# A change to a kernel

A Trainium2 kernel in raw Bass. Each change is traced through the code before it is run; then its result is given, and at the end why.

## The inputs

From the reference program:

~~~python
D_MODEL = 1024
BATCH = 1
SEQ = 256
DEPTH = 1
N_META = 16
CHUNK = 128
META_PAD = (-N_META) % CHUNK
RET_HEADS = 8
RET_DK = 64
RET_DV = 128
RET_QK_W = RET_HEADS * RET_DK
RET_V_W = RET_HEADS * RET_DV
MLA_HEADS = 8
MLA_Q_RANK = 384
MLA_KV_RANK = 256
MLA_NOPE = 64
MLA_ROPE = 32
MLA_DV = 64
MLA_QK = MLA_NOPE + MLA_ROPE
D_FF = ((-(-8 * D_MODEL // 3) + 255) // 256) * 256
ROPE_BASE = 10000.0
RMS_EPS = 1e-6
GN_EPS = 1e-5
SPLIT_SIZES = (RET_QK_W, RET_QK_W, RET_V_W, RET_V_W, MLA_Q_RANK, MLA_KV_RANK, MLA_ROPE, D_MODEL, D_MODEL)
SPLIT_IDX = tuple(int(s) for s in np.cumsum(SPLIT_SIZES)[:-1])
D_IN = int(sum(SPLIT_SIZES))
DEPTH_2 = 2
N_EVEN = (DEPTH_2 + 1) // 2
N_ODD = DEPTH_2 // 2
MIX_W = D_MODEL
A_WIDTH = MIX_W // 2
A_GROUPS = 8
A_GDIM = A_WIDTH // A_GROUPS
B_WIDTH = MIX_W // 2
B_HEADS = 8
B_HDIM = B_WIDTH // B_HEADS
QBLOCK = 128
C_HEADS = 4
C_V = MIX_W // C_HEADS
C_QK = C_V // 2
C_CHUNK = 128
CONV_W = 4
D_FF_2 = 4 * D_MODEL
EPS = 1e-6
def setup_inputs(seed=0):
    out = dict(first_inputs(seed))
    for name, value in second_inputs(seed + 1).items():
        if name != "x":
            out[name + "_2"] = value
    return out
def setup_inputs(seed=0):
    import zlib
    import numpy as np
    out = dict(_drawn_inputs(seed))
    spreads = {}
    factors = {'norm_mix_w': 2.985,
     'ret_gn_w': 6.405,
     'mla_q_norm_w': 8.0,
     'mla_kv_norm_w': 8.0,
     'norm_ffn_w': 3.245,
     'sg_ln_g_2': 3.972,
     'sg_ln_b_2': 8.0,
     'sb_q_norm_g_2': 5.48,
     'sb_k_norm_g_2': 5.459,
     'od_conv_b_2': 8.0,
     'od_i_b_2': 64.0,
     'od_out_norm_g_2': 3.643}
    for name, (base, spread) in spreads.items():
        noise = np.random.default_rng([zlib.crc32(name.encode()), seed]).standard_normal(out[name].shape)
        drawn = base * np.exp(spread * noise) if base else spread * noise
        out[name] = jnp.asarray(drawn.astype(out[name].dtype))
    for name, factor in factors.items():
        out[name] = (out[name] * factor).astype(out[name].dtype)
    return out
~~~

## The kernel

This version passes the check below. Parts that the changes do not touch are left out, as marked.

~~~python
from contextlib import ExitStack
import concourse.bass as bass
from concourse import mybir
F32 = mybir.dt.float32
F32R = mybir.dt.float32r
ALU = mybir.AluOpType
ACT = mybir.ActivationFunctionType
AX_X = mybir.AxisListType.X
P = 128
D = 1024
KT = D // P
S = 256
META = 16
L = S + META
HEADS = 8
D_FF, D_MLP = 2816, 4096
W_CHUNK = 2048
RING = 4
WARM = 10
AHEAD = 3
EPS, GN_EPS = 1e-6, 1e-5
MASKED = 1e30
KEY_BLOCKS = [(0, 128), (128, 128), (256, 16)]
LINE = 2 * S
REACH = S + P
COPIES = 32
QK_ORDER = (0, 2, 1, 3)
CONST_COLS = {}
# ... lines 29 to 35 stand in the diff
N_FREE = 3 * S
LATE_COLS = {}
_at = 0
for _name, _w in (("mask_strict", 384), ("mask_causal", 384), ("pick_head", 512)):
    LATE_COLS[_name] = (_at, _w)
    _at += _w
N_LATE = _at
PAR_COLS = {}
_at = 0
for _name, _w in (("norm_mix", 8), ("gn", 8), ("q_norm", 3), ("kv_norm", 2), ("ffn", 8), ("final", 8),
                  ("mix2", 16), ("mlp2", 16), ("conv_w", 32), ("conv_b", 8), ("on", 8), ("sb_q", 1),
                  ("sb_k", 1), ("sg_b", 8), ("decay_meta", 2), ("decay_line", 2), ("i_b", 4), ("f_b", 4)):
    PAR_COLS[_name] = (_at, _w)
    _at += _w
N_PAR = _at
REGION = {"f1": 3136, "f2": 2176, "f3": 2112, "f4": 2112, "f5": 2048, "f6": 2304}
class Lane:
    def __init__(self, engine, sems, step):
        self.engine, self.sems, self.step = engine, sems, step
        self.base, self.here, self.i, self.per = {}, {}, None, {}
# ... lines 56 to 58 left out
    def post(self, ins, name):
        ins.then_inc(self.sems[name], 1)
        self.here[name] = self.here.get(name, 0) + 1
        self.engine.wait_ge(self.sems[name], self.value(name))
    def run(self, ins):
        self.post(ins, self.step)
    def enter(self, i, per):
        self.flush()
        self.i, self.per = i, per
# ... lines 68 to 71 left out
        self.here, self.i, self.per = {}, None, {}
# ... lines 73 to 147 left out
def build(nc, w, params, consts, late, ln_gb, out):
# ... lines 149 to 156 left out
    with ExitStack() as ctx:
        def sb(name, shape, dt=F32):
            return ctx.enter_context(nc.sbuf_tensor(name, shape, dt))
        sems = Sems(lambda name: ctx.enter_context(nc.semaphore(name)))
# ... lines 161 to 169 left out
        r_all = sb("r_all", [P, 3, L])
# ... lines 171 to 173 left out
        proj = ctx.enter_context(nc.psum_tensor("proj", [P, 4, 512], F32))
        aux = ctx.enter_context(nc.psum_tensor("aux", [P, 4, 512], F32))
        def C(name):
            a, n = CONST_COLS[name]
            return cst[:, a:a + n]
# ... lines 179 to 195 left out
        def W(part, n, off, kt, cols):
            t = (whi, wlo)[part]
# ... lines 198 to 207 left out
        def bc(ap, n):
            return ap[:, None, :].to_broadcast([ap.shape[0], n, ap.shape[1]])
        eps, gn_eps, one = small[:, 0:1], small[:, 1:2], small[:, 2:3]
# ... lines 211 to 213 left out
        sums, inverse = small[:, 32:48], [small[:, 48 + 4 * e:52 + 4 * e] for e in range(2)]
# ... lines 215 to 230 left out
        low_sq = f("f4", 800, 3 * S + 2 * L)
        line, gamma = f("f6", 0, LINE)[0:8], f("f6", LINE, LINE)[0:8]
        rel_meta = f("f5", 0, S)
        sd = f("f6", 0, 2, 2, S)
        sd_meta = f("f6", 4 * S, 2, S)
        rows16 = f("f6", 2048, S)[0:16]
        d_sq = f("f2", 0, 8, S)
        free = cst[:, N_CONST:N_CONST + N_FREE]
        dec_pairs = [f("f6", 6 * S, 2, REACH), free.rearrange("p (a t) -> p a t", a=2), f("f1", 2304, 2, REACH)]
        def decays(h):
            ap = dec_pairs[h // 2 % 3][:, h % 2, :]
            return bass.AP(ap.tensor, ap.offset, [ap.ap[0], [P, 2], [1, S]])
        rg = f("f4", 0, 8, S)
        th_m = f("f5", 0, 8, S)
        q_all = f("f1", 0, 8, S)
        q_rope, q_turn, q_cos = f("f3", 0, 2, S), f("f3", 512, 2, S), f("f3", 1024, 2, S)
        k_all = f("f2", 0, 8, L)
        v_feat = f("f3", 0, 4, L)
# ... lines 249 to 256 stand in the diff
            return proj[:, 2:4, :] if h % 2 else aux[:, 0:2, :]
        ident_r, mask_r = v[:, 0, 4, 0:P], v[:, 0, 4, P:2 * P]
        def sb_z(a):
            return aux[:, 2 * (a % 2):2 * (a % 2) + 2, 0:384]
        gamma_rows = nc.dram_tensor("gamma_rows", [HEADS, COPIES, LINE], F32).ap()
        block = ctx.enter_context(nc.Block())
        FFN = dict(tag="ffn", n=D_FF // P, kt=1, k0=0)
        M0 = dict(tag="m0", n=D_MLP // 256, kt=2, k0=D_FF // P)
        M1 = dict(tag="m1", n=D_MLP // 256, kt=2, k0=D_FF // P + D_MLP // 256)
        loop_first = {d["tag"]: index[d["tag"] + "A0"] for d in (FFN, M0, M1)}
        loop_last = [index[f"{d['tag']}B{d['n'] - 1}"] for d in (FFN, M0, M1)]
        in_loop = set()
        for d in (FFN, M0, M1):
            in_loop |= set(range(loop_first[d["tag"]], loop_first[d["tag"]] + 2 * d["n"]))
        shared_turns = {index["rg0"]: ["low_norm"], index["gm3"]: ["rot"], index["uk"]: ["uk2"],
                        index["gr0"]: ["sp0"], index["gr1"]: ["sp1"], index["gr2"]: ["sp2", "sp3"], index["sv1"]: ["mixed", "ya_turn", "yb"]}
        kept_by_scalar = (index["uq0"], index["uq1"], index["uv"])
        turns_of_banks = []
# ... lines 275 to 283 left out
        def _(sp):
            def load(n, i=None):
# ... lines 286 to 288 left out
                for part in chunks[n]:
                    src, kt, width = part[:3]
                    c = None if len(part) < 4 else (part[3] if i is None else i * 2 + part[3])
                    dst = raw[:, n % RING, off:off + kt * width].rearrange("p (k n) -> p k n", k=kt)
                    for rows in ((0, P),) if n != in_halves else ((0, P // 2), (P // 2, P)):
                        rows = slice(*rows)
# ... lines 295 to 298 left out
            for half, x_sem, w_sem in ((0, "x_left", "first_left"), (1, "x_right", "raw_landed0")):
                c = slice(512 * half, 512 * half + 512)
# ... lines 301 to 341 left out
        def _(pe):
            mm = nc.tensor.matmul
            def split_mm(o, w_of, x_of, kt, first=True, last=True, skip=False, gate=None):
                ins = None
                for k in range(kt):
                    if gate:
                        gate(k)
                    for j, (a, b) in enumerate(((0, 0), (0, 1), (1, 0))):
                        ins = mm(o, w_of(a, k), x_of(b, k), start=first and k == 0 and j == 0,
                                 stop=last and k == kt - 1 and j == 2, skip_group_check=skip)
# ... lines 352 to 390 left out
            def square_pair(c, norm_no, tokens=S, second=False):
                pe.wait_ge(sems["sq_ready"], 4 * norm_no + c + 1)
                for k in (2 * c, 2 * c + 1):
                    weights = gains_and_eps[:, k:k + 1].to_broadcast([P, P]) if second else C("ones")
                    ins = mm(aux[:, 0, 0:tokens], weights, sq_of(tokens)[:, k, :], start=k == 0, stop=k == KT - 1,
                             skip_group_check=True)
                if c == 3:
                    ins.then_inc(sems["sumsq"], 1)
            def first_sums():
                for k in range(KT):
                    ins = mm(aux[:, 1, 0:S], C("ones"), sq_of(S)[:, k, :], start=k == 0, stop=k == KT - 1)
                ins.then_inc(sems["first_sums"], 1)
            def turn_norm(norm_no):
                pe.wait_ge(sems["rms_ready"], norm_no + 1)
                for b in range(2):
                    ins = mm(aux[:, 0, b:b + 1], r_all[0:1, 0, b * P:(b + 1) * P], C("ones")[0:1, 0:1], start=True, stop=True)
# ... lines 407 to 413 left out
            for k in range(KT):
# ... lines 415 to 418 left out
                for b, (t, m) in enumerate(KEY_BLOCKS):
                    ins = nc.tensor.transpose(turned(k)[:, t:t + m], x_tok[0:m, b, k * P:(k + 1) * P], C("ident")[0:m, 0:m])
# ... lines 421 to 442 left out
            for j in range(2):
                ins = mm(aux[:, j, :], C("rot_ret"), preq[:, 2 * j:2 * j + 2, :], start=True, stop=True)
# ... lines 445 to 449 left out
            for j in range(4):
                ins = mm(aux[:, j, 0:L], C("rot_ret"), prek[:, j, :], start=True, stop=True)
# ... lines 452 to 456 left out
            for b in range(2):
                for hh in range(2):
                    if b == hh == 0:
                        read_out("rv3")
                    for q in range(4):
                        ins = mm(aux[:, 2 * b + hh, q * P:(q + 1) * P], rv_feat[:, 4 * hh + q, META + b * P:META + (b + 1) * P],
                                 C("centre"), start=True, stop=True)
                    ins.then_inc(sems["rv_turned"], 1)
            pe.wait_ge(sems["rv_tok_ready"], 1)
            for h in range(HEADS):
                p0 = 32 * (h % 4)
                ins = mm(aux[p0:p0 + META, 0, (h // 4) * P:(h // 4 + 1) * P], rv_feat[:, h, 0:META], C("centre"), start=True, stop=True)
# ... lines 469 to 477 left out
            def ret_scores(a):
                for j in range(2):
                    t = META + P * (1 - j)
                    for e in range(2):
                        half = slice(64 * e, 64 * e + 64)
# ... lines 483 to 485 left out
            def ret_values(a):
                pe.wait_ge(sems["sd_ready"], 2 * a + 2)
                if a:
                    pe.wait_ge(sems["d_sq_ready"], 2 * a)
# ... lines 490 to 499 left out
            for h in range(HEADS):
# ... lines 501 to 505 left out
            mm(aux[0:96, 1, 0:L], C("rot_mla")[64:96, 0:96], akr[64:96, :], start=True, stop=True).then_inc(sems["kr_rotated"], 1)
            pe.wait_ge(sems["rv_tok_ready"], 5)
            ret_scores(0)
            for h in range(HEADS):
                def heads():
# ... lines 511 to 514 left out
                    if h % 2 == 0 and h + 2 < HEADS:
                        ret_scores(h // 2 + 1)
                project(f"rg{h}" if h < 4 else f"gm{h - 4}", t0=META, t=S, between=heads)
                if h == 0:
                    _, b = begin("low_norm")
                    pe.wait_ge(sems["low_sq_ready"], 1)
                    for j in range(3):
                        mm(proj[:, b, 0:S], C("ones"), low_sq[:, j * S:(j + 1) * S], start=j == 0, stop=j == 2)
                    for j in range(2):
                        ins = mm(proj[:, b + 1, 0:L], C("ones"), low_sq[:, 3 * S + j * L:3 * S + (j + 1) * L], start=j == 0, stop=j == 1)
# ... lines 525 to 537 left out
                n = index["uk"]
                for c in range(4):
                    if c % 2 == 0:
                        b = begin("uk2" if c else n)[1]
                    ins = split_mm(proj[:, b + c % 2, 0:L], lambda a, k: W(a, n, 0, 2, 512)[:, k, c * P:(c + 1) * P],
                                   lambda a, k: ckv_split(a, k), 2)
                    if c == 1:
                        ins.then_inc(sems["first_keys"], 1)
                finish(ins)
            def values(b, o):
                n = index["uv"]
                t, m = KEY_BLOCKS[b]
                return split_mm(o, lambda a, k: ckv_split(a, k)[:, t:t + m], lambda a, k: W(a, n, 0, 2, 512)[:, k, :], 2)
            pe.wait_ge(sems["low_done"], 1)
            pe.wait_ge(sems["d_sq_ready"], 7)
            for b in range(2):
                mm(aux[:, 1, b:b + 1], r_all[0:1, 1, b * P:(b + 1) * P], C("ones")[0:1, 0:1], start=True, stop=True)
            for b, (t, m) in enumerate(KEY_BLOCKS):
                ins = mm(aux[0:m, 1, 2 + b:3 + b], r_all[0:1, 2, t:t + m], C("ones")[0:1, 0:1], start=True, stop=True)
# ... lines 557 to 565 stand in the diff
            mm(proj[:, b, :], C("rot_mla"), q_rope, start=True, stop=True).then_inc(sems["q_mla_rotated"], 1)
            keys()
            def mla_scores(h):
                if h >= 2:
                    pe.wait_ge(sems["mla_exp"], h - 1)
                for b in range(2):
                    ins = mm(scores_of(h)[:, b, 0:L], q_all[0:96, h, b * P:(b + 1) * P], k_all[0:96, h, :], start=True, stop=True)
                ins.then_inc(sems["mla_scores"], 1)
            def mla_turn(h):
                pe.wait_ge(sems["mla_exp"], h + 1)
                if h:
                    pe.wait_ge(sems["pt_ready"], h)
                if h % 2 == 0 and h:
                    pe.wait_ge(sems["o_mla_ready"], h // 2)
                for j, (t, m) in enumerate(KEY_BLOCKS):
                    for b in range(2):
                        o = aux[:, 2, j * S + b * P:j * S + (b + 1) * P] if j < 2 else aux[0:m, 3, b * P:(b + 1) * P]
                        ins = nc.tensor.transpose(o, prob[:, h % 2, b, t:t + m], C("ident"))
                ins.then_inc(sems["prob_turned"], 1)
            def mla_values(a):
                pe.wait_ge(sems["pt_ready"], 2 * a + 2)
                pe.wait_ge(sems["inv_ready"], a + 1)
                for b in range(2):
                    for e in range(2):
                        inv = inverse[a % 2][:, 2 * e + b:2 * e + b + 1].to_broadcast([P, 64])
                        ins = mm(aux[64 * e:64 * e + 64, 2, b * P:(b + 1) * P], inv, C("ident"), start=True, stop=True)
# ... lines 592 to 595 left out
                        ins = mm(aux[64 * e:64 * e + 64, 3, S:2 * S], v_tok[0:m, j, 64 * h:64 * h + 64], pt[e][0:m, j, :],
                                 start=j == 0, stop=j == 2)
                ins.then_inc(sems["mla_out"], 1)
            def half_chunk(name, j):
                n = index[name]
                tokens, t0 = (u, META) if name[0] == "g" else (v, 0)
                if j == 0:
                    pe.wait_ge(sems["lo_ready"], n + 1)
                    pe.wait_ge(sems["proj_free"], max(order[n] - 1, order["uk2"] + 1))
                    if name == "gr0":
                        pe.wait_ge(sems["v_tok_ready"], 3)
                def rows_ready(k):
                    if k % 4 == 0:
                        pe.wait_ge(sems["y_ret_ready"], k // 4 + 1)
                ins = split_mm(proj[:, order[n] % 2, j * S:(j + 1) * S], lambda a, k: W(a, n, 0, KT, 256)[:, k, j * P:(j + 1) * P],
                               lambda a, k: tokens[:, a, k, t0:t0 + S], KT, gate=rows_ready if name == "ro0" and j == 0 else None)
                if j:
                    finish(ins)
            def spread_pair(i):
# ... lines 615 to 621 stand in the diff
            read_out("uk")
            pe.wait_ge(sems["q_mla_roped"], 1)
            mla_scores(0)
            pe.wait_ge(sems["q_mla_roped"], 2)
            mla_scores(1)
            pe.wait_ge(sems["lo_ready"], index["uv"] + 1)
            read_out("uk2")
            values(0, proj[:, 0, :])
            values(1, proj[:, 1, :]).then_inc(sems["v_rows"], 1)
            finish(values(2, aux[0:META, 2, :]))
            pe.wait_ge(sems["v_tok_ready"], 1)
            pe.wait_ge(sems["q_mla_roped"], 4)
            for a in range(4):
                first, second = f"gr{2 * a}" if a < 2 else f"ro{2 * a - 4}", f"gr{2 * a + 1}" if a < 2 else f"ro{2 * a - 3}"
                mla_turn(2 * a)
                if a < 3:
                    mla_scores(2 * a + 2)
                half_chunk(first, 0)
# ... lines 640 to 644 left out
                if a == 0:
                    pe.wait_ge(sems["gn_factor"], 1)
# ... lines 647 to 682 left out
            def hidden_layer(d, norm_no):
# ... lines 684 to 698 left out
                def down(n, k, i=None, first=False, last=False):
                    pe.wait_ge(sems["lo_ready"], at(lambda m: m + 1, n, i))
                    pe.wait_ge(sems["hidden_ready"], k0 + k + 1 if i is None else i * 2 + (k0 + k + 1))
                    for q in range(kt):
                        for j in range(8):
                            ins = None
                            for s, (a, b) in enumerate(((0, 0), (0, 1), (1, 0))):
                                ins = mm(aux[:, j // 2, (j % 2) * S:(j % 2 + 1) * S],
                                         W(a, n, 0, kt, D)[:, q, j * P:(j + 1) * P], v[:, b, 2 * (k % 2) + q, :],
                                         start=first and q == 0 and s == 0 and j % 2 == 0,
                                         stop=last and q == kt - 1 and s == 2, skip_group_check=True)
# ... lines 710 to 733 left out
            for g in range(8):
                ins = nc.tensor.transpose(aux[:, 2 + g // 4, (g % 4) * P:(g % 4 + 1) * P], f("f6", 0, 8, P)[:, g, :], C("ident"))
            ins.then_inc(sems["sg_turned"], 1)
            project_tokens("za2")
            for i in range(8):
# ... lines 739 to 742 left out
                ins = mm(aux[0:16, 0, 0:S], C("pick16")[:, 14 - 2 * i:30 - 2 * i], f("f2", 0, 8, S)[:, i, :], start=i == 0, stop=i == 7)
# ... lines 744 to 753 left out
            def sb_scores(a):
                if a >= 2:
                    pe.wait_ge(sems["sb_attn"], a - 1)
                for e in range(2):
                    p0, z = 64 * e, sb_z(a)[:, e]
                    mm(z[:, 0:S], sb_k[p0:p0 + 64, a, 0:P], sb_q[p0:p0 + 64, a, :], start=True, stop=False, skip_group_check=True)
                    mm(z[:, S:S + P], sb_k[p0:p0 + 64, a, P:S], sb_q[p0:p0 + 64, a, P:S], start=False, stop=False, skip_group_check=True)
                for e in range(2):
                    diagonal = sb_z(a)[:, e].rearrange("p (b t) -> p b t", b=3)[:, 0:3:2]
                    ins = mm(diagonal, ident_r, bc(mask_r, 2), start=False, stop=False, skip_group_check=True)
                ins.then_inc(sems["sb_scores"], 1)
            def sb_suffix(a):
                pe.wait_ge(sems["sb_soft"], a + 1)
                soft = f("f1", 768 * a, 2, 384)
                for e in range(2):
                    z = sb_z(a)[:, e]
                    mm(z[:, 0:384], C("neg_tri"), soft[:, e, :], start=False, stop=False, skip_group_check=True)
                    ins = mm(z[:, P:S], C("neg_ones"), soft[:, e, S:S + P], start=False, stop=True, skip_group_check=True)
                ins.then_inc(sems["sb_suffix"], 1)
            def sb_values(a):
# ... lines 774 to 776 left out
                for e in range(2):
                    h = 2 * a + e
                    o = proj[64 * e:64 * e + 64, bank, (a % 2) * S:(a % 2 + 1) * S]
                    mm(o[:, 0:S], sb_v[:, 0, 64 * h:64 * h + 64], attn[:, e, 0:S], start=True, stop=False, skip_group_check=True)
                    ins = mm(o[:, P:S], sb_v[:, 1, 64 * h:64 * h + 64], attn[:, e, S:S + P], start=False, stop=True,
                             skip_group_check=True)
# ... lines 783 to 806 left out
            for q in range(4):
                for j in range(2):
                    ins = nc.tensor.transpose(proj[:, b + q // 2, (q % 2) * S + j * P:(q % 2) * S + (j + 1) * P],
                                              vg[:, j, q * P:(q + 1) * P], C("ident"))
# ... lines 811 to 836 left out
            for j in range(2):
                for b in range(2):
                    ins = nc.tensor.transpose(aux[0:4, 1 + j, b * P:(b + 1) * P], gat[:, 8 * b + 4 * j:8 * b + 4 * j + 4], C("ident"))
# ... lines 840 to 843 left out
            for b in range(2):
                ins = nc.tensor.transpose(aux[:, 0, 4 * b:4 * b + 4], rows[0:4, 0, b * P:(b + 1) * P], C("ident")[0:4, 0:4])
# ... lines 846 to 848 left out
            for h in range(4):
                pick = LC("pick_head")[0:4, h * P:(h + 1) * P]
                mm(aux[:, h, 0:S], pick, rows[0:4, 1, :], start=True, stop=True)
                ins = mm(aux[:, h, S:2 * S], pick, rows[0:4, 2, :], start=True, stop=True)
# ... lines 853 to 863 left out
            def o_values(h):
# ... lines 865 to 868 left out
                mm(aux[:, 2, 0:S], C("ones"), osd[:, 0:S], start=True, stop=False, skip_group_check=True)
                mm(aux[:, 2, P:S], C("ones"), osd[:, S:S + P], start=False, stop=True,
                   skip_group_check=True).then_inc(sems["o_den"], 1)
# ... lines 872 to 874 left out
                for j in range(2):
                    c = 256 * h + 128 * j
                    mm(aux[:, 3, j * S:(j + 1) * S], ov[:, 0, c:c + P], osd[:, 0:S], start=True, stop=False, skip_group_check=True)
                    ins = mm(aux[:, 3, j * S + P:(j + 1) * S], ov[:, 1, c:c + P], osd[:, S:S + P], start=False, stop=True,
                             skip_group_check=True)
                ins.then_inc(sems["o_num"], 1)
            def o_sum(h):
                pe.wait_ge(sems["o_squares"], h + 1)
                for j in range(2):
                    ins = mm(aux[:, h % 2, 0:S], C("ones"), osq[:, 2 * h + j, :], start=j == 0, stop=j == 1)
# ... lines 885 to 912 left out
            for k in range(KT):
                if k % 2 == 0:
                    pe.wait_ge(sems["final_ready"], k // 2 + 1)
                for b in range(2):
                    bank = proj[:, 2 * b + k // 4, :]
                    ins = nc.tensor.transpose(bank[:, (k % 4) * P:(k % 4 + 1) * P], x2[:, k, b * P:(b + 1) * P], C("ident"))
# ... lines 919 to 921 left out
        def _(eng):
# ... lines 923 to 940 left out
            def root(src, dst, scale, eps_ap, name):
                A.post(act(dst, src, ACT.Sqrt, bias=eps_ap, scale=scale), name)
            def table_for(func):
                A.run(act(small[:, 17:18], one, func))
# ... lines 945 to 949 left out
            table_for(ACT.Sqrt)
            eng.wait_ge(sems["par_in"], 16)
            def scaled(k):
                eng.wait_ge(sems["x_turned"], k + 1)
                A.post(act(u[:, 0, k, :], turned(k), ACT.Copy, scale=V("norm_mix", k)), "u_hi")
# ... lines 955 to 969 left out
            root(aux[:, 0, 0:L], r_all[:, 0, :], 1.0 / D, eps, "root_ready")
# ... lines 971 to 974 left out
            for name in ("rq0", "rq1", "rk0", "rk1", "rv0", "rv1", "rv2", "rv3", "c0", "c1", "c2"):
# ... lines 976 to 978 left out
                if name == "rv0":
                    eng.wait_ge(sems["gamma_arg"], 1)
                    A.post(act(gamma, gamma, ACT.Exp), "gamma_ready")
                    nc.scalar.dma_start(gamma_rows, gamma[:, None, :].to_broadcast([HEADS, COPIES, LINE])).then_inc(sems["gamma_out"], 16)
                    for g in range(2):
                        A.post(act(sd_meta[:, g, :], rel_meta, ACT.Exp, scale=lg_meta[:, g:g + 1]), "dec_meta")
# ... lines 985 to 990 left out
            def low_norm(b):
                eng.wait_ge(sems["low_sumsq"], 1)
                root(proj[:, b, 0:S], r_all[:, 1, 0:S], 1.0 / 384, eps, "root_ready")
                root(proj[:, b + 1, 0:L], r_all[:, 2, :], 1.0 / 256, eps, "root_ready")
                for j in range(3):
                    A.post(act(v[:, 0, j, :], acq[:, j, :], ACT.Copy, scale=V("q_norm", j)), "low_hi")
                for j in range(2):
                    A.post(act(ckv_split(0, j), ackv[:, j, :], ACT.Copy, scale=V("kv_norm", j)), "low_hi")
            def ret_squares(h):
                eng.wait_ge(sems["y_ret_part"], h + 1)
                A.post(act(d_sq[:, h, :], aux[:, 2 * (h % 2) + 1, 0:S], ACT.Square), "d_sq_ready")
            for h in range(HEADS):
# ... lines 1003 to 1014 left out
                if h < 4:
                    eng.wait_ge(sems["gate_scaled"], h + 1)
                    A.post(act(proj[:, b:b + 2, 0:S], rg[:, 2 * h:2 * h + 2, :], ACT.Tanh, scale=0.5), "gate_tanh")
                    if h == 0:
                        table_for(ACT.Sqrt)
                else:
                    read_out(name)
                    t = th_m[:, 2 * (h - 4):2 * (h - 4) + 2, :]
                    A.post(act(t, t, ACT.Tanh, scale=0.5), "gate_tanh")
            def gate(j):
                read_out(f"gr{j}")
                t = yr[:, 2 * j:2 * j + 2, :]
                A.post(act(t, t, ACT.Tanh, scale=0.5), "gate_tanh")
            def mla_exp(h):
# ... lines 1029 to 1031 left out
                for b in range(2):
                    ins = act(prob[:, h % 2, b, :], scores_of(h)[:, b, 0:L], ACT.Exp, bias=nb[h % 2][:, b:b + 1], scale=rq_tok[:, b:b + 1],
# ... lines 1034 to 1037 left out
            def y_ret_hi(e):
                eng.wait_ge(sems["chunk_used"], index["uv"] + 1)
                read_out("sp3" if e else "sp1")
                heads = slice(4 * e, 4 * e + 4)
                A.post(act(v[:, 0, heads, :], rg[:, heads], ACT.Copy, scale=0.5), "y_ret_hi")
# ... lines 1043 to 1045 left out
            def y_mla_hi(a):
                eng.wait_ge(sems["chunk_used"], index["gr3"] + 1)
                eng.wait_ge(sems["o_mla_ready"], a + 1)
                A.post(act(u[:, 0, a, META:L], o_mla(a), ACT.Copy), "y_mla_hi")
            def query_part(j):
                n = index[f"uq{j}"]
                eng.wait_ge(sems["chunk_used"], n + 1)
                pb = 2 * j
                A.run(act(q_rope[:, j, :], proj[:, pb + 1, 0:S], ACT.Copy))
                for e in range(2):
                    half = slice(64 * e, 64 * e + 64)
                    ins = act(q_pairs[0:64, e, 2 * j:2 * j + 2, :], proj[half, pb, :].rearrange("p (a t) -> p a t", a=2), ACT.Copy)
                    if e == 0:
                        A.run(ins)
                A.post(ins, "q_kept")
            q_pairs = q_all.rearrange("p (a e) t -> p e a t", e=2)
            pump(index["uq0"])
            query_part(0)
            query_part(1)
# ... lines 1065 to 1071 stand in the diff
            eng.wait_ge(sems["low_tok"], 1)
            eng.wait_ge(sems["chunk_used"], index["uv"] + 1)
            A.post(act(v_tok[0:META, 2, :], aux[0:META, 2, :], ACT.Copy, scale=low_tok[0:META, 2:3]), "v_tok_ready")
            for b in range(2):
                ins = act(v_tok[:, b, :], proj[:, b, :], ACT.Copy, scale=low_tok[:, b:b + 1])
                A.post(ins, "v_tok_ready")
            mla_exp(1)
            for a in range(4):
                first, second = index["gr0"] + 2 * a, index["gr0"] + 2 * a + 1
                pump(first - 1)
                if a < 3:
                    mla_exp(2 * a + 2)
                    mla_exp(2 * a + 3)
                if a < 2:
                    gate(2 * a)
                mla_factor(a)
                if a == 1:
                    y_ret_hi(1)
                pump(second - 1)
# ... lines 1091 to 1101 left out
            for j in range(4):
                eng.wait_ge(sems["merged"], j + 1)
                A.post(act(v[:, 0, 2 * j:2 * j + 2, :], yr[:, 2 * j:2 * j + 2], ACT.Copy, scale=0.5), "merged_hi")
# ... lines 1105 to 1107 left out
            def norm(source, gain, norm_no, eps_ap=eps):
                for c in range(4):
                    if isinstance(source, str):
                        if c == 3:
                            table_for(ACT.Sqrt)
# ... lines 1113 to 1117 left out
                    for k in (2 * c, 2 * c + 1):
                        A.post(act(u[:, 0, k, META:L], x2[:, k, :], ACT.Copy, scale=gain(k)), "u_hi")
# ... lines 1120 to 1124 left out
                root(aux[:, 0, 0:S], r_all[:, 0, 0:S], 1.0 / D, eps_ap, "root_ready")
            def hidden_layer(d):
                tag, n_h, k0 = d["tag"], d["n"], d["k0"]
                g = loop_first[tag]
                def step(n, k, i=None):
# ... lines 1130 to 1139 left out
                    if tag == "ffn":
                        eng.wait_ge(sems["ffn_gate_scaled"], kk(1))
                        A.post(act(proj[:, 2 * (k % 2), 0:S], f("f1", 0, S), ACT.Tanh, scale=0.5), "ffn_gate_tanh")
# ... lines 1143 to 1165 left out
            table_for(ACT.Sqrt)
            norm(0, lambda k: both_gains[:, k:k + 1], 2, eps_ap=eps_sq)
            eng.wait_ge(sems["first_sums"], 1)
            root(aux[:, 1, 0:S], r_all[:, 1, 0:S], 1.0 / D, eps, "first_root")
# ... lines 1170 to 1176 left out
            A.post(act(rows16, aux[0:16, 0, 0:S], ACT.Sqrt, bias=eps[0:16], scale=1.0 / 64), "sb_root")
            table_for(ACT.Gelu_apprx_tanh)
            pump(index["za3"])
            def sb_exp_abs(a):
# ... lines 1181 to 1183 left out
                A.run(act(soft, soft, ACT.Exp, scale=-1.0))
            def sb_log(a):
                soft = f("f1", 768 * a, 2, 384)
                A.post(act(soft, soft, ACT.Ln, bias=one), "sb_log")
# ... lines 1188 to 1193 left out
            table_for(ACT.Sqrt)
# ... lines 1195 to 1198 left out
            A.post(act(stat[:, 4:6], stat[:, 2:4], ACT.Sqrt, bias=eps, scale=1.0 / 512), "vg_root")
# ... lines 1200 to 1238 left out
            A.run(act(ab, ab, ACT.Exp, scale=-1.0))
            A.post(act(ab, ab, ACT.Ln, bias=one), "gates_log")
            conv_out, th = f("f3", 0, 8, S), f("f2", 0, 8, S)
            ow_all, em_all = f("f6", 0, 1536), f("f1", 2072, 4, S)
            def conv_tanh(j):
                eng.wait_ge(sems["conv_ready"], j + 1)
                pair = slice(2 * QK_ORDER[j], 2 * QK_ORDER[j] + 2)
                A.post(act(th[:, pair, :], conv_out[:, pair, :], ACT.Tanh, scale=0.5), "conv_tanh")
            def conv_first(j):
                c = QK_ORDER[j]
                read_out(f"qk{c}")
                for k in (2 * c, 2 * c + 1):
                    A.post(act(conv_out[:, k, :], f("f1", 0, 8, S + 3)[:, k, 0:S], ACT.Identity, bias=V("conv_b", k), scale=V("conv_w", k)),
                           "conv_first")
            def weight_exps():
                eng.wait_ge(sems["o_spread"], 1)
                for h in range(4):
                    w = f("f6", 384 * h, 384)
                    A.run(act(w[:, 0:S], aux[:, h, 0:S], ACT.Relu, bias=neg_a[:, h:h + 1]))
                    A.run(act(w[:, S:384], aux[:, h, P:S], ACT.Relu, bias=neg_a[:, 4 + h:5 + h]))
                A.post(act(ow_all, ow_all, ACT.Exp, scale=-1.0), "ow_exp")
                A.post(act(em_all, aux[:, :, S:2 * S], ACT.Exp, scale=-1.0), "em_ready")
# ... lines 1261 to 1275 left out
            def o_squares(h):
                eng.wait_ge(sems["o_num"], h + 1)
                for k in (2 * h, 2 * h + 1):
                    A.run(act(f("f1", 0, 8, S)[:, k, :], aux[:, 3, (k % 2) * S:(k % 2 + 1) * S], ACT.Copy, scale=V("on", k)))
                A.post(act(f("f2", 0, 8, S)[:, 2 * h:2 * h + 2, :], aux[:, 3, :].rearrange("p (a t) -> p a t", a=2), ACT.Square), "o_squares")
            def o_root(h):
                eng.wait_ge(sems["o_mean"], h + 1)
                A.post(act(r_all[:, 2, 0:S], r_all[:, 2, 0:S], ACT.Sqrt), "o_root")
            def o_gate(h):
                read_out(f"og{h}")
                t = f("f4", 0, 8, S)[:, 2 * h:2 * h + 2, :]
                A.post(act(t, t, ACT.Tanh, scale=0.5), "gate_tanh")
            def y_hi(h):
                eng.wait_ge(sems["y_odd_val"], h + 1)
                A.post(act(v[:, 0, 2 * h:2 * h + 2, :], f("f1", 0, 8, S)[:, 2 * h:2 * h + 2, :], ACT.Copy, scale=0.5), "y_odd_hi")
# ... lines 1291 to 1294 left out
            table_for(ACT.Sqrt)
# ... lines 1296 to 1325 left out
        def _(eng):
            ve = nc.vector
# ... lines 1328 to 1330 left out
            def tt(o, a, b, op):
                return ve.tensor_tensor(o, a, b, op)
            def stt(o, a, s, b, op0, op1):
                return ve.scalar_tensor_tensor(out=o, in0=a, scalar=s, in1=b, op0=op0, op1=op1)
            def ts(o, a, s, op, s2=None, op2=None):
                return ve.tensor_scalar(o, a, s, s2, op) if op2 is None else ve.tensor_scalar(o, a, s, s2, op, op2)
            def split(n, i=None):
# ... lines 1338 to 1340 left out
                if n in query_chunks:
                    lo, src, hi = by_kind(wlo[:, s, 0:wd]), by_head(raw[:, s, 0:wd]), by_kind(hi32(whi[:, s, 0:wd]))
                    B.run(tt(lo[0], src[0], hi[0], ALU.subtract))
                    B.post(tt(lo[1], src[1], hi[1], ALU.subtract), "lo_ready")
                    return
                B.post(tt(wlo[:, s, 0:wd], raw[:, s, 0:wd], whi[:, s, 0:wd].bitcast(F32), ALU.subtract), "lo_ready")
# ... lines 1347 to 1358 left out
            def hi32(ap):
                return ap.bitcast(F32)
            B.run(ve.memset(eps, EPS))
            B.run(ve.memset(eps_sq, EPS * EPS))
            B.run(ve.memset(gn_eps, GN_EPS))
            B.post(ve.memset(one, 1.0), "small_ready")
            B.post(ve.memset(warm, 0.0), "warm_ready")
            def keep(k):
                B.post(ve.tensor_copy(x_all[:, k, :], turned(k)), "x_ready")
            def first_lo(k):
                eng.wait_ge(sems["u_hi"], k + 1)
                ins = stt(u[:, 1, k, :], turned(k), V("norm_mix", k), hi32(u[:, 0, k, :]), ALU.mult, ALU.subtract)
# ... lines 1371 to 1374 left out
            def lo_pair(c, gain, norm_no, x=x2, t0=META):
                for k in (2 * c, 2 * c + 1):
                    eng.wait_ge(sems["u_hi"], 8 * norm_no + k + 1)
                    ins = stt(u[:, 1, k, t0:L], x[:, k, :], gain(k), hi32(u[:, 0, k, t0:L]), ALU.mult, ALU.subtract)
# ... lines 1379 to 1389 left out
            B.post(tt(wlo[:, 0, 0:1024], raw[:, 0, 0:1024], hi32(whi[:, 0, 0:1024]), ALU.subtract), "first_left_lo")
# ... lines 1391 to 1395 left out
            B.post(tt(wlo[:, 0, 1024:2048], raw[:, 0, 1024:2048], hi32(whi[:, 0, 1024:2048]), ALU.subtract), "lo_ready")
# ... lines 1397 to 1406 left out
            r1 = r_all[:, 0, :]
            B.post(ve.reciprocal(r1, r1), "rms_ready")
# ... lines 1409 to 1416 left out
            B.run(tt(q_ret, rot, bc(C("sin_ret")[:, META:L], 4), ALU.mult))
            B.run(tt(preq, preq, bc(C("cos_ret")[:, META:L], 4), ALU.mult))
# ... lines 1419 to 1429 left out
            B.run(tt(k_ret, aux[:, :, 0:L], bc(C("sin_ret"), 4), ALU.mult))
            B.run(tt(prek, prek, bc(C("cos_ret"), 4), ALU.mult))
# ... lines 1432 to 1438 left out
            for j in range(4):
                eng.wait_ge(sems["rv_turned"], j + 1)
                B.post(ve.tensor_copy(rv_tok[:, j // 2, 512 * (j % 2):512 * (j % 2 + 1)], aux[:, j, :]), "rv_tok_ready")
            eng.wait_ge(sems["rv_turned"], 5)
            B.post(ve.tensor_copy(rv_meta, aux[:, 0, 0:S].rearrange("p (a t) -> p a t", a=2)), "rv_tok_ready")
# ... lines 1444 to 1451 left out
            B.run(tt(krr, aux[64:96, 1, 0:L], C("sin_mla")[64:96, :], ALU.mult))
            B.run(tt(akr[64:96, :], akr[64:96, :], C("cos_mla")[64:96, :], ALU.mult))
            B.post(tt(krr, krr, akr[64:96, :], ALU.add), "kr_roped")
            def low_norm():
                eng.wait_ge(sems["root_ready"], 3)
                freed(ve.reciprocal(r_all[:, 2, :], r_all[:, 2, :]))
            def low_lo():
                for j in range(3):
                    eng.wait_ge(sems["low_hi"], j + 1)
                    B.run(stt(v[:, 1, j, :], acq[:, j, :], V("q_norm", j), hi32(v[:, 0, j, :]), ALU.mult, ALU.subtract))
                for j in range(2):
                    eng.wait_ge(sems["low_hi"], j + 4)
                    ins = stt(ckv_split(1, j), ackv[:, j, :], V("kv_norm", j), hi32(ckv_split(0, j)), ALU.mult, ALU.subtract)
# ... lines 1465 to 1480 left out
            for h in range(HEADS):
# ... lines 1482 to 1497 left out
                if h % 2 == 0 and h + 2 < HEADS:
# ... lines 1499 to 1511 left out
            rkv = r_all[:, 2, :]
            k_pairs = k_all.rearrange("p (a e) t -> p e a t", e=2)
            eng.wait_ge(sems["low_turned"], 1)
            B.run(ve.tensor_copy(low_tok[0:META, 2:3], aux[0:META, 1, 4:5]))
            B.post(ve.tensor_copy(low_tok[:, 0:2], aux[:, 1, 2:4]), "low_tok")
            B.run(ve.reciprocal(rq_tok, aux[:, 1, 0:2]))
# ... lines 1518 to 1521 left out
            B.run(tt(q_cos, q_rope, bc(C("cos_mla")[:, META:L], 2), ALU.mult))
            eng.wait_ge(sems["q_mla_rotated"], 1)
            rotated = proj[:, 2 * (order["rot"] % 2), :].rearrange("p (a t) -> p a t", a=2)
            freed(tt(q_turn, rotated, bc(C("sin_mla")[:, META:L], 2), ALU.mult))
            q_quads = q_all.rearrange("p (j i) t -> p i j t", i=4)
            def rope_part(i):
                part = slice(32 * i, 32 * i + 32)
                B.post(tt(q_quads[64:96, i], q_turn[part], q_cos[part], ALU.add), "q_mla_roped")
            def mla_max(h):
                eng.wait_ge(sems["mla_scores"], h + 1)
                B.run(ve.reduce_max(mx[h % 2], scores_of(h)[:, :, 0:L], AX_X))
                B.post(tt(nb[h % 2], mx[h % 2], neg_rq, ALU.mult), "neg_max")
            def mla_inverse(a):
                eng.wait_ge(sems["mla_exp"], 2 * a + 2)
                B.post(ve.reciprocal(inverse[a % 2], sums[:, 4 * a:4 * a + 4]), "inv_ready")
            def mla_keep(h):
                eng.wait_ge(sems["prob_turned"], h + 1)
                B.post(ve.tensor_copy(pt[h % 2].rearrange("p a t -> p (a t)"), aux[:, 2:4, :].rearrange("p a t -> p (a t)")[:, 0:3 * S]), "pt_ready")
# ... lines 1540 to 1552 left out
                freed(stt(y2, y2, 1.0, src, ALU.add, ALU.mult))
            def y_ret_part(i):
                eng.wait_ge(sems["gn_spread"], i + 1)
                src = proj[:, order[f"sp{i}"] % 2, :].rearrange("p (b t) -> p b t", b=2)
                freed(tt(rg[:, 2 * i:2 * i + 2], rg[:, 2 * i:2 * i + 2], src, ALU.mult))
            def y_ret_lo(e):
                eng.wait_ge(sems["y_ret_hi"], e + 1)
                heads = slice(4 * e, 4 * e + 4)
                B.post(stt(v[:, 1, heads, :], rg[:, heads], 0.5, hi32(v[:, 0, heads, :]), ALU.mult, ALU.subtract), "y_ret_ready")
            def y_mla_lo(a):
                eng.wait_ge(sems["y_mla_hi"], a + 1)
                B.post(tt(u[:, 1, a, META:L], o_mla(a), hi32(u[:, 0, a, META:L]), ALU.subtract), "y_mla_ready")
            rope_part(0)
            key_part(0)
            rope_part(1)
            key_part(1)
            mla_max(0)
            mla_max(1)
            rope_part(2)
# ... lines 1572 to 1578 stand in the diff
                if a < 3:
                    mla_max(2 * a + 2)
                mla_inverse(a)
                pump(first - 2)
                mla_keep(2 * a + 1)
                if a < 3:
                    mla_max(2 * a + 3)
                if a == 1:
                    y_ret_lo(0)
                (gate_part if a < 2 else gated_part)(2 * (a % 2))
                if a < 2:
                    y_ret_part(2 * a)
                mla_out(a)
                if a == 1:
                    y_ret_part(3)
                pump(second - 2)
                if a == 1:
                    y_ret_lo(1)
# ... lines 1597 to 1606 left out
            def merge(j):
# ... lines 1608 to 1612 left out
                pair = slice(2 * j, 2 * j + 2)
# ... lines 1614 to 1617 left out
            def merged_lo(j):
                pair = slice(2 * j, 2 * j + 2)
                eng.wait_ge(sems["merged_hi"], j + 1)
                B.post(stt(v[:, 1, pair, :], yr[:, pair], 0.5, hi32(v[:, 0, pair, :]), ALU.mult, ALU.subtract), "merged_ready")
# ... lines 1622 to 1639 left out
            rms, half_rms = r_all[:, 0, 0:S], r_all[:, 1, 0:S]
            def token_factors(no):
                eng.wait_ge(sems["r_turned"], no)
                B.post(ve.tensor_copy(r_tok, aux[:, 0, 0:2]), "r_tok_ready")
            def norm_scale(norm_no):
                eng.wait_ge(sems["root_ready"], norm_no + 3)
                B.post(ve.reciprocal(rms, rms), "rms_ready")
            def hidden_layer(d, no, gain=None, norm_no=None):
                tag, n_h, k0 = d["tag"], d["n"], d["k0"]
                g = loop_first[tag]
                def step(n, k, i=None):
# ... lines 1651 to 1659 left out
                    if tag == "ffn":
# ... lines 1661 to 1667 left out
                        B.post(tt(v[:, 1, slot, :], hid, hi32(v[:, 0, slot, :]), ALU.subtract), "hidden_ready")
                    else:
# ... lines 1670 to 1673 left out
                        B.post(tt(v[:, 1, slot:slot + 2, :], hid, hi32(v[:, 0, slot:slot + 2, :]), ALU.subtract), "hidden_ready")
# ... lines 1675 to 1704 left out
            rf = r_all[:, 1, 0:S]
# ... lines 1706 to 1717 left out
            B.run(ve.tensor_copy(f("f5", 0, 16, 64)[0:16], C("ident")[0:16, 0:16][:, :, None].to_broadcast([16, 16, 64])))
            B.run(ve.tensor_copy(ident_r, C("ident")))
            B.run(ts(mask_r, LC("mask_strict")[:, 0:P], 1.0, ALU.subtract, MASKED, ALU.mult))
            qk_raw(0, 1)
            eng.wait_ge(sems["first_root"], 1)
            B.run(ve.reciprocal(rf, rf))
# ... lines 1724 to 1744 left out
            B.post(ve.reciprocal(rows16, rows16), "sb_factor")
# ... lines 1746 to 1752 left out
            B.run(ve.reduce_sum(stat[:, 0:2], za[:, :, 512:1024], AX_X))
            B.run(ts(stat[:, 0:2], stat[:, 0:2], 1.0 / 512, ALU.mult))
            for b in range(2):
                ins = ts(vg[:, b, :], za[:, b, 512:1024], stat[:, b:b + 1], ALU.subtract)
# ... lines 1757 to 1761 left out
            B.run(ve.reciprocal(stat[:, 4:6], stat[:, 4:6]))
# ... lines 1763 to 1782 left out
            for g in range(8):
                c = slice(g * 64, (g + 1) * 64)
# ... lines 1785 to 1791 left out
            freed(tt(v[:, 1, 0:4, :], proj[:, pb:pb + 2, :].rearrange("p a (b t) -> p (a b) t", b=2), hi32(v[:, 0, 0:4, :]), ALU.subtract))
            for a in range(2):
                eng.wait_ge(sems["y_even_hi"], a + 2)
                bank = proj[:, 2 * (order["yb"] % 2) + a, :].rearrange("p (b t) -> p b t", b=2)
                pair = slice(4 + 2 * a, 6 + 2 * a)
                B.post(tt(v[:, 1, pair, :], bank, hi32(v[:, 0, pair, :]), ALU.subtract), "proj_free" if a else "yb_ready")
# ... lines 1798 to 1813 left out
            B.run(ve.memset(ones_row, 1.0))
            B.run(ve.memset(conv_in[:, :, 0:3], 0.0))
            eng.wait_ge(sems["gates_log"], 1)
            ab = f("f6", 0, 8).rearrange("p (b c) -> p b c", b=2)
            B.post(stt(ga[:, :, 4:8], ga[:, :, 4:8], 0.0, ab, ALU.min, ALU.subtract), "gates_ready")
            qk_part(0)
            def row_sums():
                eng.wait_ge(sems["gates_turned"], 1)
                B.run(ve.tensor_copy(rows[:, 1, :], aux[0:4, 2, 0:S]))
                B.run(ve.tensor_tensor_scan(cum, ones_row, rows[:, 1, :], 0.0, ALU.mult, ALU.add))
                B.run(tt(rows[:, 0, :], aux[0:4, 1, 0:S], cum, ALU.subtract))
                B.run(ve.tensor_tensor_scan(rows[:, 1, :], rows[:, 0, :], rows[:, 0, :], 0.0, ALU.max, ALU.max))
# ... lines 1826 to 1844 left out
            dmax, mean = r_all[:, 1, 0:S], r_all[:, 2, 0:S]
# ... lines 1846 to 1863 left out
            def o_norm(h):
                eng.wait_ge(sems["o_root"], h + 1)
                B.run(ve.reciprocal(mean, mean))
# ... lines 1867 to 1872 left out
            def y_lo(h):
                eng.wait_ge(sems["y_odd_hi"], h + 1)
                pair = slice(2 * h, 2 * h + 2)
                B.post(stt(v[:, 1, pair, :], oh[:, pair, :], 0.5, hi32(v[:, 0, pair, :]), ALU.mult, ALU.subtract), "y_odd_ready")
            def weight_mask():
                eng.wait_ge(sems["ow_exp"], 1)
                ow4 = f("f6", 0, 4, 3, P)[:, :, 0:3:2, :]
                B.run(tt(ow4, ow4, LC("mask_causal")[:, None, None, 0:P].to_broadcast([P, 4, 2, P]), ALU.mult))
# ... lines 1881 to 1928 left out
def host_constants():
    import numpy as np
    def rope(half, rows):
        inv = np.float32(10000.0) ** (-np.arange(half, dtype=np.float32) / np.float32(half))
        ang = np.arange(L, dtype=np.float32)[None, :] * inv[rows % half][:, None]
        return np.cos(ang), np.sin(ang)
    def rotation(size, starts, half):
        m = np.zeros((P, size), np.float32)
        for s in starts:
            for j in range(half):
                m[s + half + j, s + j] = -1.0
                m[s + j, s + half + j] = 1.0
        return m
    p = np.arange(P)
    one = np.ones((P, P), np.float32)
    cr, sr = rope(32, p)
    cos_m, sin_m = rope(16, p)
    pair = (p[:, None] // 64 + 14 == np.arange(30)[None, :]).astype(np.float32)
    rel_meta = np.maximum(META + np.arange(S)[None, :] - p[:, None] % 32, 0).astype(np.float32)
# ... lines 1948 to 1954 stand in the diff
    for h in range(4):
        pick[h, h] = 1.0
    lates = {"mask_strict": p[:, None] < t, "mask_causal": p[:, None] <= t, "pick_head": pick.reshape(P, 512)}
    late = np.concatenate([np.asarray(lates[k], np.float32) for k in LATE_COLS], 1)
    return np.ascontiguousarray(consts), np.ascontiguousarray(late)
def packed_vectors(a):
    import numpy as np
    def col(x):
        return np.reshape(x, (-1, P)).T
    def rows(x):
        return np.broadcast_to(np.reshape(x, (1, -1)), (P, np.size(x)))
    fwd, bwd = np.ravel(a["ret_decay_fwd"]), np.ravel(a["ret_decay_bwd"])
    decay_line = np.zeros((P, 2), np.float32)
    decay_line[0:HEADS, 0], decay_line[0:HEADS, 1] = fwd, bwd
    parts = {"norm_mix": col(a["norm_mix_w"]), "gn": col(a["ret_gn_w"]), "q_norm": col(a["mla_q_norm_w"]),
             "kv_norm": col(a["mla_kv_norm_w"]), "ffn": col(a["norm_ffn_w"]), "final": col(a["norm_final_w"]),
             "mix2": col(a["mix_norm_g_2"]), "mlp2": col(a["mlp_norm_g_2"]), "conv_w": col(a["od_conv_w_2"]),
             "conv_b": col(a["od_conv_b_2"]), "on": col(a["od_out_norm_g_2"]),
             "sb_q": col(np.tile(np.ravel(a["sb_q_norm_g_2"]), 2)), "sb_k": col(np.tile(np.ravel(a["sb_k_norm_g_2"]), 2)),
             "sg_b": col(a["sg_b_2"]), "decay_meta": np.repeat(np.reshape(fwd, (2, 4)), 32, 1).T, "decay_line": decay_line,
             "i_b": rows(a["od_i_b_2"]), "f_b": rows(a["od_f_b_2"])}
    params = np.ascontiguousarray(np.concatenate([parts[k] for k in PAR_COLS], 1))
    ln_gb = np.ascontiguousarray(np.stack([rows(a["sg_ln_g_2"]), rows(a["sg_ln_b_2"])], 1))
# ... lines 1978 to 2001 left out
~~~

## The check

Each version is built for the chip and then run in the instruction-level simulator with its race detector on. The run must end, and the outputs must be finite and agree with the reference within bounds. A version can fail by a data race, a semaphore race, a deadlock, NaN or inf, wrong values, a read of memory that it has not written, or a refusal by the build. The simulator fills memory that was never written with NaN and refuses most reads of bytes that still belong to an earlier tile.

## Change 1, to the kernel above

~~~diff
--- before.py
+++ after.py
@@ -29,7 +29,7 @@
 _at = 0
 for _name, _w in (("ident", 128), ("ones", 128), ("pick16", 30), ("neg_tri", 128), ("neg_ones", 128),
                   ("rot_ret", 128), ("rot_mla", 128), ("cos_ret", L), ("sin_ret", L), ("cos_mla", L),
-                  ("sin_mla", L), ("centre", 128), ("pick8", 16)):
+                  ("sin_mla", L), ("centre", 128), ("pick1", 33)):
     CONST_COLS[_name] = (_at, _w)
     _at += _w
 N_CONST = _at
@@ -249,8 +249,10 @@
         v_tok = f("f6", 0, 3, 512)
         prob = f("f1", 2048, 2, 2, L)
         pt = (f("f6", 1536, 3, S), cst[:, late_at:late_at + 3 * S].rearrange("p (a t) -> p a t", a=3))
-        rows8 = r_all[0:8, 1, 0:S]
+        rows8 = r_all[:, 1, 0:S]
+        rows8_split = v[:, :, 7, :]
         yr = f("f3", 0, 8, S)
+        spread_r = v[:, 0, 6, 0:P]
         def o_mla(a):
             return free[:, a * S:(a + 1) * S] if a < 3 else kr[:, 0:S]
         def scores_of(h):
@@ -557,9 +559,11 @@
             ins.then_inc(sems["low_turned"], 1)
             query_chunk(0)
             query_chunk(1)
+            pe.wait_ge(sems["d_sq_ready"], HEADS)
             for h in range(HEADS):
-                pe.wait_ge(sems["d_sq_ready"], h + 1)
-                ins = mm(aux[0:8, 0, 0:S], C("pick8")[:, 7 - h:15 - h], d_sq[:, h, :], start=h == 0, stop=h == HEADS - 1)
+                quarter, turn = slice(32 * (h % 4), 32 * (h % 4) + 32), h // 4
+                ins = mm(aux[quarter, 0, 0:S], C("pick1")[:, 1 - turn:33 - turn], d_sq[:, h, :], start=turn == 0, stop=turn == 1,
+                         skip_group_check=True)
             ins.then_inc(sems["gn_var"], 1)
             _, b = begin("rot")
             pe.wait_ge(sems["q_kept"], 2)
@@ -615,7 +619,10 @@
                 m, _ = begin(f"sp{i}")
                 for e in range(2):
                     h = 2 * i + e
-                    ins = mm(proj[:, m % 2, e * S:(e + 1) * S], C("ident")[0:8, h:h + 1].to_broadcast([8, P]), rows8, start=True, stop=True)
+                    quarter = slice(32 * (h % 4), 32 * (h % 4) + 32)
+                    pick = spread_r[quarter, h // 4:h // 4 + 1].to_broadcast([32, P])
+                    for part in range(2):
+                        ins = mm(proj[:, m % 2, e * S:(e + 1) * S], pick, rows8_split[quarter, part, :], start=part == 0, stop=part == 1)
                 ins.then_inc(sems["gn_spread"], 1)
             pe.wait_ge(sems["gn_root"], 1)
             pe.wait_ge(sems["kr_copied"], 1)
@@ -1065,7 +1072,7 @@
             table_for(ACT.Sqrt)
             pump(index["uq1"])
             eng.wait_ge(sems["gn_var"], 1)
-            A.post(act(rows8, aux[0:8, 0, 0:S], ACT.Sqrt, bias=gn_eps[0:8], scale=1.0 / P), "gn_root")
+            A.post(act(rows8, aux[:, 0, 0:S], ACT.Sqrt, bias=gn_eps, scale=1.0 / P), "gn_root")
             table_for(ACT.Exp)
             pump(index["uk"])
             mla_exp(0)
@@ -1572,7 +1579,10 @@
             rope_part(3)
             pump(index["uq1"])
             eng.wait_ge(sems["gn_root"], 1)
-            B.post(ve.reciprocal(rows8, rows8), "gn_factor")
+            B.run(ve.tensor_copy(spread_r, C("ident")))
+            B.run(ve.reciprocal(rows8, rows8))
+            B.run(ve.tensor_copy(rows8_split[:, 0, :], rows8))
+            B.post(tt(rows8_split[:, 1, :], rows8, hi32(rows8_split[:, 0, :]), ALU.subtract), "gn_factor")
             for a in range(4):
                 first, second = index["gr0"] + 2 * a, index["gr0"] + 2 * a + 1
                 mla_keep(2 * a)
@@ -1948,7 +1958,7 @@
     line = np.broadcast_to(np.arange(LINE, dtype=np.float32)[None, :] + 1 - S, (P, LINE))
     parts = {"ident": np.eye(P), "ones": one, "pick16": pair, "neg_tri": -np.tril(one), "neg_ones": -one,
              "rot_ret": rotation(P, (0, 64), 32), "rot_mla": rotation(P, (0, 32, 64, 96), 16), "cos_ret": cr, "sin_ret": sr,
-             "cos_mla": cos_m, "sin_mla": sin_m, "centre": np.eye(P) - one / P, "pick8": np.repeat(np.arange(16)[None] == 7, P, 0)}
+             "cos_mla": cos_m, "sin_mla": sin_m, "centre": np.eye(P) - one / P, "pick1": np.repeat(np.arange(33)[None] == 1, P, 0)}
     consts = np.concatenate([np.asarray(parts[k], np.float32) for k in CONST_COLS] + [line, rel_meta], 1)
     t = np.concatenate([np.arange(S), np.arange(P)])[None, :]
     pick = np.zeros((P, 4, P), np.float32)
~~~

### Trace

1. The diff, hunk by hunk.
- Constants: `pick8` (16 columns) becomes `pick1` (33 columns), so `cst` grows by 17 floats, 68 bytes a partition.
- `rows8` widens from partitions 0:8 to all 128 of `r_all[:, 1, 0:S]`. New names are `rows8_split = v[:, :, 7, :]` and `spread_r = v[:, 0, 6, 0:P]`.
- Variance sums: one wait for `d_sq_ready` at 8, then eight matmuls into 32-partition quarters of `aux` bank 0.
- `spread_pair`: two matmuls per head, from `spread_r` and `rows8_split`, into `proj`.
- ScalarE root runs on 128 partitions.
- VectorE: copy of ident, reciprocal, high copy and low subtract, with `gn_factor` posted by the last.
- Host: `pick1` is one at column 1.

2. Variance sums by hand. `quarter` is `32*(h%4)` onwards and `turn = h // 4`. For h=0 the slice is `pick1[:, 1:33]`, 32 wide, with its one at position 0, so output partition 0 gets the column sum of `d_sq[:, 0, :]`. For h=3 the output is 96:128 and partition 96 gets head 3. For h=4, `pick1[:, 0:32]` has its one at position 1, so partition 1 gets head 4 while partition 0 gets +0. For h=7, partition 97 gets head 7. Thus head h sits at partition 32*(h%4) + h//4.

3. Could one `start` erase another group's bits? The Trainium skill's PSUM page says `first_mm` clears a bank only over the 32-partition quadrants written. Each of h=0..3 starts its own quadrant and h=4..7 adds with `start=False`. Each quadrant sees exactly one start and then one accumulation, so all 128 partitions are written properly.

4. Is every `d_sq` written before its read? The single wait asks for 8 = HEADS posts of `d_sq_ready`, and `ret_squares` posts one for each h. None of the eight matmuls comes before that wait. ScalarE's squares do not depend on these sums, so the moved wait forms no cycle in the printed lines.

5. The root reads `aux[:, 0, 0:S]` after `gn_var`, posted by the h=7 matmul; matmuls complete in program order. Unused partitions hold 0, giving sqrt(0 + 1e-5), about 0.00316, whose reciprocal is about 316: finite. `gn_eps` is a 128-partition column set by `memset` early. No NaN enters here.

6. Does the wider `rows8` overwrite something live? `r_all[:, 1, 0:S]` held the query root. Its printed PE reader is the transposing matmul over `r_all[0:1, 1, ...]`, which precedes `gn_var` on PE. VectorE takes the query factor from `aux[:, 1, 0:2]`, not from these rows. The key factor is `r_all[:, 2, :]`, a different row. No conflict shows.

7. Next, `aux` bank 0 after the sums. The next printed writer is `mla_scores(0)`, and `pe.wait_ge(sems["gn_root"], 1)` stands before it. The widened ScalarE read is therefore complete before the bank is overwritten.

8. Slots 6 and 7 of `v`. Query high and low parts occupy slots 0 to 2. `ckv_split` is defined in lines left out; whether it reaches slot 6 is not printed, so no finding rests on it. Later writers: `y_ret_hi(0)` takes slots 0..3. `y_ret_hi(1)` takes 4..7 and first calls `read_out("sp3")`, which follows VectorE's read of the last spread result, hence all spread matmuls. `y_ret_lo(1)` waits for `y_ret_hi` at 2. The reuse is ordered.

9. VectorE's new chain: copy to `spread_r`, reciprocal of `rows8`, high copy, low subtract. `B.run` is a posted step followed by a wait, as `Lane.run` shows, so the same-engine hand-offs do not rely on DRAIN. The last post is `gn_factor`, after all three buffers are written. PE waits `gn_factor` at 1 in the a == 0 arm; its position relative to the first `spread_pair` lies partly in omitted lines. The subtract's two SBUF inputs both start at partition 0, so no quadrant mismatch arises.

10. Operand legality in `spread_pair`. For h=3 both operands start at partition 96, have 32 partitions and share their base; the broadcast weights are [32, 128] and the moving operand is [32, 256]. The output is 128 partitions by 256 columns within one 512-column bank. Both operands lie in `v`, so their types match. High starts the accumulation and low finishes it for each head before the next head's `start`, so the two halves of the bank do not lose a pending sum.

11. Which value does `pick` select? `spread_r` is a straight copy of the 128x128 identity: entry [p, c] is 1 only if p == c. For h=0, partitions 0..31 and column 0 put the one at partition 0, which is head 0's row. For h=4, column 1 puts the one at partition 1, which is head 4's row. Both are right.

12. For h=1, `quarter` is 32:64 and the column is `h // 4` = 0. Entries [32..63, 0] of the identity are all 0. Is another pattern written into `spread_r`? The only printed writer before use is `ve.tensor_copy(spread_r, C("ident"))`, and the host table is `np.eye(P)`, with no repetition per quarter. Head 1's factor sits at partition 32, whose one is in column 32, not 0. The weights are therefore zero and both parts contribute 0 × finite = 0.

13. The same holds for h=2 (64:96, column 0), h=3 (96:128, column 0), h=5 (32:64, column 1), h=6 and the last, h=7 (96:128, column 1). Six of eight heads receive factor 0. `y_ret_part` then does `rg[:, 2*i:2*i+2] * src`: for i=0, head 0 survives and head 1 becomes zero; for i=1, heads 2 and 3 both vanish; i=2 keeps head 4 only; i=3 loses both. The `y_ret_hi` and `y_ret_lo` splits carry zeros into the `ro` projections.

14. Weighing. Sums, root, buffer reuse and printed waits appear ordered, and the zero weights produce finite numbers. The column choice in `pick` is wrong on every schedule and removes three quarters of the retention output, which `ret_gn_w` scaled by 6.405 makes significant. The omitted extent of `ckv_split` leaves a smaller chance of an earlier race. The forecast is finite but wrong outputs.

Verdict before the run: it gives wrong values (chance of passing: 3 in 100).

### Result

The version failed with a data race.

~~~text
PsumBankConflict: PSUM bank conflict (core 0): PE WRITE(proj) and the earlier PE WRITE(proj) both use PSUM bank 0, partitions 0-31, and nothing orders them: the earlier instruction is PE instruction #1233 and engine PE is only synchronized with PE instructions through #1195. PSUM collision: two Tensor Engine matmuls from different row tiles (stationary operands at SBUF partitions 0 and 32, tiling mode 32x128) write the same PSUM bank quadrant (partitions 0-127 and 0-127) without ordering. The PE array runs different row tiles of one tiling mode concurrently; on trn2 this is NRT error 1004 (PSUM_COLLISION) at 4 or more fp32 columns per matmul and silently wrong sums at 1-2 columns.
Prior Instruction I-1733 :  PE Matmult out=[dt.float32@proj_set:[[2048, 128], [1, 256]]] in=[dt.float32r@v_set+3840:[[4096, 32], [1, 256]], dt.float32r@v_set+1536:[[4096, 32], [0, 128]]] start_tensor_calc=False stop_tensor_calc=True tile_size=(32, 128) tile_position=(0, 0) 
Current Instruction I-1734 :  PE Matmult out=[dt.float32@proj_set+256:[[2048, 128], [1, 256]]] in=[dt.float32r@v_set+132864:[[4096, 32], [1, 256]], dt.float32r@v_set+132608:[[4096, 32], [0, 128]]] start_tensor_calc=True stop_tensor_calc=False tile_size=(32, 128) tile_position=(32, 0) 
~~~

## Trying a fix

The message names two matmuls of `spread_pair(0)` in `proj` bank 0. I-1733 is head 0's low part: `v_set+3840`, tile position (0, 0). I-1734 is head 1's high part: `v_set+132864`, or 32 * 4096 + 1792, at (32, 0). The change's `quarter` slices both operands to 32 partitions, so consecutive heads use different row tiles, while both outputs span all partitions of one bank. Queue order does not order row tiles. Every pair has this slip; the variance sums differ only in column tile. One repair is to use one row tile for both heads. Contracting all 128 partitions supplies it without a stall, and column `32 * (h % 4) + h // 4` of the identity selects the head's row. That also mends the zero weights of steps 12 and 13, which the conflict hid.

~~~diff
--- before.py
+++ after.py
@@ -620,8 +620,8 @@
                 for e in range(2):
                     h = 2 * i + e
-                    quarter = slice(32 * (h % 4), 32 * (h % 4) + 32)
-                    pick = spread_r[quarter, h // 4:h // 4 + 1].to_broadcast([32, P])
+                    row = 32 * (h % 4) + h // 4
+                    pick = spread_r[:, row:row + 1].to_broadcast([P, P])
                     for part in range(2):
-                        ins = mm(proj[:, m % 2, e * S:(e + 1) * S], pick, rows8_split[quarter, part, :], start=part == 0, stop=part == 1)
+                        ins = mm(proj[:, m % 2, e * S:(e + 1) * S], pick, rows8_split[:, part, :], start=part == 0, stop=part == 1)
                 ins.then_inc(sems["gn_spread"], 1)
             pe.wait_ge(sems["gn_root"], 1)
~~~

All spread matmuls now use the full 128 rows, so no two row tiles meet in a bank. Heads 0 to 7 select rows 0, 32, 64, 96, 1, 33, 65 and 97. The other rows are written and finite, about 316 at most, and their weights are zero. No space, wait or count changes. The remaining risk is a later fault in left-out lines, such as a use of slots 6 or 7 of `v`, which seems small. Chance of passing: 91 in 100.

The patched version passed the check.

The run confirms that with all 128 partitions contracted in one row tile, the conflict is gone and the outputs agree; the patched version was not run on a chip. The patch cures the fault and adds no wait. It gives up the 32-partition contraction of the spread but keeps the high and low split. The identity column was mended in the same patch, so neither mend was tested alone.

## Why change 1 failed

The deciding rule is in the message and in the Trainium skill's PSUM page: different row tiles may not write one bank and quadrant at the same time, even at disjoint columns, and software must keep them apart. Before the change, every spread matmul read partitions 0:8 of both operands, hence one row tile, where queue order is enough. The fault is real on a chip: for colliding writes of 4 or more fp32 columns the page gives error 1004, and these write 256.

The trace in hindsight. Step 10 went wrong. It noted that the operands "start at partition 96, have 32 partitions and share their base" and checked one bank's capacity and the accumulation order. It never compared h=0 (base 0) with h=1 (base 32), whose outputs are `e * S` halves of the same `proj[:, m % 2]`. Its claim that low finishes for each head "before the next head's `start`" is false: the two heads use different row tiles, which the array runs concurrently. Those printed lines, with no wait between the two heads, show the collision. Step 3 checked only the written-bits. Its matmuls have K=128 and differ in output quarter, so they are column tiles, which may share a bank.

Steps 12 and 13 found a second, genuine fault: column `h // 4` gives zero weights for six heads. The message supports the addressing, since 132608 = 32*4096 + 6*256 is column 0. Its effect on the outputs was not run. The patched version does not have it, because `row = 32 * (h % 4) + h // 4` picks the diagonal one.

Step 14 took the printed ordering as sound and forecast finite but wrong outputs, whereas the run stopped at the bank conflict. The only race it allowed for was one tied to `ckv_split`, the wrong place.

To carry over. When a change narrows matmul operands to 32- or 64-partition slices chosen by a loop index, list each matmul's start partition beside its PSUM bank and quadrants. Unordered neighbours of one tiling mode with different row starts must not share a bank and quadrant, even at disjoint columns.
